# A change to a kernel

A Trainium2 kernel in raw Bass. Each change is traced through the code before it is run; then its result is given, and at the end why.

## The inputs

From the reference program:

~~~python
D_MODEL = 1024
BATCH = 1
SEQ = 128
DEPTH = 2
DEC_BATCH = 1
DEC_SEQ = 256
PAST_LEN = 128
GRID_W = 64
CHUNK = 128
EPS = 1e-6
A_GROUPS = 8
A_GROUP_DIM = 64
A_WIDTH = A_GROUPS * A_GROUP_DIM
B_HEADS = 8
B_QK_DIM = 64
B_V_DIM = 2 * B_QK_DIM
B_QK_WIDTH = B_HEADS * 2 * B_QK_DIM
B_WIDTH = B_HEADS * B_V_DIM
ROPE_THETA = 10000.0
ROPE_AXIS_DIM = B_QK_DIM // 2
ROPE_FREQS = ROPE_AXIS_DIM // 2
C_GROUPS = 4
C_GROUP_DIM = 128
C_WIDTH = C_GROUPS * C_GROUP_DIM
N_BRANCHES = 3
SPLIT_SIZES = (A_WIDTH, A_WIDTH, B_QK_WIDTH, B_QK_WIDTH, B_WIDTH, C_WIDTH, N_BRANCHES * D_MODEL)
IN_COLS = A_WIDTH * 2 + B_QK_WIDTH * 2 + B_WIDTH + C_WIDTH + N_BRANCHES * D_MODEL
N_EXPERTS = 16
N_EXPERT_GROUPS = 4
EXPERTS_PER_GROUP = N_EXPERTS // N_EXPERT_GROUPS
TOP_K = 2
D_EXPERT = 512
kernel_name = "hybrid_flow_prefix_diffattn_gmlp_fnet_moe"
_drawn_inputs = setup_inputs
def setup_inputs(seed: int = 0) -> dict:
    key = jax.random.key(seed)
    ks = iter(jax.random.split(key, 40))
    f32 = jnp.float32
    def nrm(shape, scale=1.0):
        return jax.random.normal(next(ks), shape, f32) * scale
    D = D_MODEL
    return {
        'x_prompt': nrm((BATCH, SEQ, D)),
        'x_sample': nrm((DEC_BATCH, DEC_SEQ, D)),
        'cache_k': nrm((DEC_BATCH, DEPTH, PAST_LEN, B_HEADS, 2 * B_QK_DIM)),
        'cache_v': nrm((DEC_BATCH, DEPTH, PAST_LEN, B_HEADS, B_V_DIM)),
        'c': nrm((DEC_BATCH, D)),
        'c_ctx': nrm((D,)),
        'w_mod': nrm((DEPTH, D, 6 * D), 0.1 * D ** -0.5),
        'b_mod': nrm((DEPTH, 6 * D), 0.02),
        'norm1_w': 1.0 + nrm((DEPTH, D), 0.02),
        'norm2_w': 1.0 + nrm((DEPTH, D), 0.02),
        'w_in': nrm((DEPTH, D, IN_COLS), D ** -0.5),
        'a_norm_w': 1.0 + nrm((DEPTH, A_WIDTH), 0.02),
        'a_w_s': nrm((DEPTH, A_GROUPS, CHUNK, CHUNK), CHUNK ** -0.5),
        'a_b_s': 1.0 + nrm((DEPTH, A_GROUPS, CHUNK), 0.1),
        'q_norm_w': 1.0 + nrm((DEPTH, B_QK_DIM), 0.02),
        'k_norm_w': 1.0 + nrm((DEPTH, B_QK_DIM), 0.02),
        'lambda_qk': nrm((DEPTH, 4, B_QK_DIM), 0.1),
        'subln_w': 1.0 + nrm((DEPTH, B_V_DIM), 0.02),
        'w_br_a': nrm((DEPTH, A_WIDTH, D), A_WIDTH ** -0.5),
        'w_br_b': nrm((DEPTH, B_WIDTH, D), B_WIDTH ** -0.5),
        'w_br_c': nrm((DEPTH, C_WIDTH, D), C_WIDTH ** -0.5),
        'w_out': nrm((DEPTH, D, D), D ** -0.5),
        'router_w': nrm((D, N_EXPERTS), D ** -0.5),
        'router_b': nrm((N_EXPERTS,), 0.01),
        'w_e_gate': nrm((DEPTH, N_EXPERTS, D, D_EXPERT), D ** -0.5),
        'w_e_up': nrm((DEPTH, N_EXPERTS, D, D_EXPERT), D ** -0.5),
        'w_e_down': nrm((DEPTH, N_EXPERTS, D_EXPERT, D), D_EXPERT ** -0.5),
    }
def setup_inputs(seed=0):
    import zlib
    import numpy as np
    out = dict(_drawn_inputs(seed))
    spreads = {}
    factors = {'cache_k': 3.346,
     'cache_v': 2.938,
     'norm1_w': 2.834,
     'norm2_w': 8.0,
     'a_norm_w': 8.0,
     'a_b_s': 8.0,
     'q_norm_w': 8.0,
     'k_norm_w': 2.8,
     'lambda_qk': 8.0,
     'subln_w': 8.0,
     'router_b': 6.254}
    for name, (base, spread) in spreads.items():
        noise = np.random.default_rng([zlib.crc32(name.encode()), seed]).standard_normal(out[name].shape)
        drawn = base * np.exp(spread * noise) if base else spread * noise
        out[name] = __import__('jax').numpy.asarray(drawn.astype(out[name].dtype))
    for name, factor in factors.items():
        out[name] = (out[name] * factor).astype(out[name].dtype)
    return out
~~~

## The kernel

This version passes the check below. Parts that the changes do not touch are left out, as marked.

~~~python
import math
import concourse.bass as bass
from concourse import mybir
F32 = mybir.dt.float32
F32R = mybir.dt.float32r
I32 = mybir.dt.int32
ACT = mybir.ActivationFunctionType
ALU = mybir.AluOpType
AX = mybir.AxisListType
P = 128
DEPTH = 2
D = 1024
NT = 3
T = NT * P
KD = D // P
W = 512
IN_COLS = 7680
HEADS = 8
MAPS = 2
DQ = 64
EPS = 1e-6
# ... lines 22 to 27 stand in the diff
MOD_FRONT = (0, 1, 2, 3)
MOD_DENSE = (6, 7, 8, 9)
# ... lines 30 to 42 left out
USES = [("in", b, 0, 4) for b in W_IN_ORDER]
# ... lines 44 to 54 left out
def lay_stream():
    chunks, low, counts, dense, moe = [], [], {}, [], []
# ... lines 57 to 64 left out
        for half in range(2):
# ... lines 66 to 101 left out
BR_USES = [u for u, use in enumerate(USES) if use[0] == "br"]
# ... lines 103 to 111 left out
R_YA = R_SV + 4
AUX = R_YA + 4
# ... lines 114 to 129 stand in the diff
    yc_hi=4, yc_ready=4, dft_copied=4,
    qk_sumsq=6, qk_summed=6, qk_meansq=2, qk_root=2, qk_normed=1, rope_ready=1,
# ... lines 132 to 136 left out
    logit_acc=1, logit_copied=1, score_done=1, mask_done=1, slot_acc=1, slot_done=1, flag_ready=1,
# ... lines 138 to 149 left out
SLOT_BASE = 0
def build(nc, io):
    sems = {}
    def sem(name):
        if name not in sems:
            sems[name] = nc.alloc_semaphore(name)
        return sems[name]
    def at(name, l, k):
        return l * PER[name] + CREDIT.get(name, 0) + k
    top = [(nc.sbuf_base + 63) // 64 * 64]
    def place(name, shape, dt, offset=None):
        size = 4 * math.prod(shape[1:])
        if offset is None:
            offset = top[0]
            top[0] += (size + 31) // 32 * 32
        return nc.alloc_sbuf_tensor_at(name, shape, dt, offset=offset)
    def room(size):
        offset = top[0]
        top[0] += size
        return offset
    x = place("x", [P, NT, D], F32)
# ... lines 171 to 177 stand in the diff
    assert 4 * KD * T == 4 * (RING_MOE - RING) * 2 * W
    wxh = place("wxh", [P, RING_MOE, 2, W], F32R, wh_at)
    wxl = place("wxl", [P, RING_MOE, 2, W], F32R, wl_at)
    gbc_at = top[0]
# ... lines 182 to 184 left out
    r_ya, r_yc, r_kc, r_z = room(12288), room(12288), room(8192), room(14336)
    uv = place("uv", [P, NT, 2 * W], F32, r_uv)
    merged = place("merged", [P, NT, D], F32, r_uv)
    xn = place("xn", [P, NT, D], F32, r_uv)
    qk = place("qk", [P, HEADS, 2, NT, P], F32, r_qk)
    ybT = place("ybT", [P, HEADS, 2, T], F32R, r_qk)
    modrow = place("modrow", [P, 2, W], F32, r_vv)
    brow = place("brow", [1, 4, W], F32, r_vv + 4096)
    own = [place("own0", [P, 4, W], F32, r_ya), place("own1", [P, 4, W], F32, r_ya + 8192),
# ... lines 194 to 200 stand in the diff
    gs_last = place("gs_last", [P, NT, W], F32, r_yc + 6144)
    yaT = place("yaT", [P, 2, 4, T], F32R, r_ya)
    ycT = place("ycT", [P, 2, 4, T], F32R, r_yc)
    mT = place("mT", [P, 2, KD, T], F32R, r_ya)
# ... lines 205 to 226 left out
    h2 = place("h2", [P, NT, D], F32, r_qk)
# ... lines 228 to 236 left out
    rt = place("rt", [P, 8, 192], F32, r_z)
    ident = place("ident", [P, P], F32)
    tri = place("tri", [P, 2, P], F32, r_kc + 7168)
# ... lines 240 to 246 stand in the diff
    rank_tri = place("rank_tri", [P, EG, EG], F32)
    sel2 = place("sel2", [P, 2], F32)
    selb = place("selb", [P, 2, P], F32)
    rope0 = place("rope0", [P, 2, 2, P], F32, r_yc + 9216)
# ... lines 251 to 258 stand in the diff
    mcol = place("mcol", [P, 32], F32)
    qkn = place("qkn", [P, 2, MAPS, DQ], F32)
# ... lines 261 to 263 left out
    scl = place("scl", [P, 2, KD, 2], F32)
    shf = place("shf", [P, 2, KD, 2], F32)
# ... lines 266 to 269 left out
    es = place("es", [P, 2, 3, MAPS], F32)
    er = place("er", [P, 3, MAPS], F32)
# ... lines 272 to 278 stand in the diff
    assert top[0] <= nc.sbuf_usable_end, (top[0], nc.sbuf_usable_end)
    ps = nc.alloc_psum_tensor("ps", [P, 8, W], F32)
    h2_rows = nc.dram_tensor("h2_rows", (T, ROW), F32).ap()
# ... lines 282 to 288 left out
    class Chain:
        def __init__(self, eng, name):
            self.eng, self.sem, self.n = eng, nc.alloc_semaphore(name), 0
        def link(self, ins):
            self.n += 1
            ins.then_inc(self.sem, 1)
            self.eng.wait_ge(self.sem, self.n)
# ... lines 296 to 434 left out
    def tensor_program(pe):
# ... lines 436 to 442 left out
        def transpose(out, in_, **kw):
            n = in_.shape[0]
            return pe.transpose(out, in_, ident[0:n, 0:n])
# ... lines 446 to 476 left out
        def gates_before(l, n, g):
            return 2 * GATE_BLOCKS.index((l, n)) + g
# ... lines 479 to 487 left out
        def block_columns(blocks, n):
            i = [m for _, m in blocks].index(n)
            turn_columns(blocks[i][0], n, i % 2, 5, 8 * n)
        def block_gate(blocks, n, g, bank=2):
            i = [m for _, m in blocks].index(n)
            l = blocks[i][0]
            pe.wait_ge(sem("gate_done"), gates_before(l, n, g))
            spread_gate(l, n, i % 2, bank, g)
# ... lines 496 to 506 left out
        for l in range(DEPTH):
            def aux_start(r):
                if r >= 2:
                    pe.wait_ge(sem("aux_free"), at("aux_free", l, r - 1))
                return ps[:, 6 + r % 2, :]
            def norm_round(which, r0, k):
                out = ps[:, 6 + (r0 + k) % 2, :]
                if k < 2:
                    aux_start(r0 + k)
                elif k % 2 == 0:
                    pe.wait_ge(sem("full_even"), at("full_even", l, (which * KD + k) // 2))
                else:
                    pe.wait_ge(sem("full_odd"), at("full_odd", l, (which * KD + k - 1) // 2))
                for t in range(NT):
                    if k == 0:
                        pe.wait_ge(sem("xn_done"), at("xn_done", l, which * NT + t + 1))
                    last = transpose(out[:, t * P:(t + 1) * P], xn[:, t, k * P:(k + 1) * P])
                last.then_inc(sem("aux_ready"), 1)
# ... lines 525 to 529 left out
            pe.wait_ge(sem("col_ready"), at("col_ready", l, 1))
# ... lines 531 to 552 left out
                                    pe.wait_ge(sem("hT_ready"), at("hT_ready", l, k + 1))
# ... lines 554 to 600 left out
                    out_mm(t, 3).then_inc(sem("out_tile"), 1)
                pe.wait_ge(sem("out_tile"), at("out_tile", l, NT))
# ... lines 603 to 607 left out
                    pe.wait_ge(sem("aux_free"), at("aux_free", l, R_DFT))
# ... lines 609 to 640 left out
                    pe.wait_ge(sem("gate_done"), gates_before(l, 4, 1))
                    spread_gate(l, 5, 1, 0, 1)
                elif p == 67:
                    pe.wait_ge(sem("gate_done"), gates_before(l, 5, 2))
# ... lines 645 to 658 left out
                last.then_inc(sem("aux_ready"), 1)
                out = aux_start(R_DFT + 3 * g + 1)
                pe.matmul(out[:, 0:256], f_in[:, 0, c], dft_pr[:, :, :].rearrange("p s n -> p (s n)"),
                          start=True, stop=True).then_inc(sem("aux_ready"), 1)
# ... lines 663 to 667 left out
                last.then_inc(sem("aux_ready"), 1)
# ... lines 669 to 675 left out
                last.then_inc(sem("aux_ready"), 1)
# ... lines 677 to 686 left out
                last.then_inc(sem("aux_ready"), 1)
# ... lines 688 to 694 left out
                last.then_inc(sem("aux_ready"), 1)
# ... lines 696 to 741 left out
            pe.wait_ge(sem("aux_free"), at("aux_free", l, AUX))
# ... lines 743 to 763 left out
            for h in range(HEADS):
# ... lines 765 to 776 left out
                last.then_inc(sem("aux_ready"), 1)
            pump(4)
            for k in range(KD):
# ... lines 780 to 785 left out
                last.then_inc(sem("aux_ready"), 1)
            pump(PAIRS_OUT - 2)
            pe.wait_ge(sem("out_evac"), at("out_evac", l, 1))
            blocks = beside_router(l)
            more = l + 1 < DEPTH
            def part(n, half):
                block_part(blocks, n, half)
            if more:
                part(0, 0)
                part(0, 1)
                part(1, 0)
                part(1, 1)
            else:
# ... lines 799 to 881 stand in the diff
                    last = pe.matmul(out, pick[:, k % 2, t, :], tokens_r[:, t, :], start=t == 0, stop=t == NT - 1)
# ... lines 883 to 933 left out
                pe.wait_ge(sem("gate_done"), gates_before(l, 11, 2))
            def expert(e, k):
# ... lines 936 to 962 left out
                for i in range(4):
                    down_pair(e, HEAD + i + (0 if last else 8), i)
                    if i == 0 and pairs and not last:
# ... lines 966 to 986 stand in the diff
            expert_loop(pe, expert)
# ... lines 988 to 1028 left out
    def scalar_program(act):
        chain = Chain(act, "act_chain")
        link = chain.link
# ... lines 1032 to 1056 left out
        def gate_row(l, n, bank, g):
            act.wait_ge(sem("gate_acc"), 2 * GATE_BLOCKS.index((l, n)) + g + 1)
            act.activation(gbc[:, n // 10, g, (n % 2) * W:(n % 2 + 1) * W], ps[:, bank, :], ACT.Copy
                           ).then_inc(sem("gate_done"), 1)
# ... lines 1061 to 1064 left out
        def block_row(blocks, n):
            i = [m for _, m in blocks].index(n)
            if i >= 2 and blocks[i - 2][1] not in GATES:
                act.wait_ge(sem("col_acc"), COL_BLOCKS.index(blocks[i - 2]) + 1)
            mod_row(*blocks[i], i % 2, i % 2)
# ... lines 1070 to 1077 left out
        for dst, src in first_loads():
# ... lines 1079 to 1087 left out
        for l in range(DEPTH):
# ... lines 1089 to 1124 left out
                act.wait_ge(sem("aux_ready"), at("aux_ready", l, r + 1))
# ... lines 1126 to 1129 left out
                act.wait_ge(sem("aux_ready"), at("aux_ready", l, r0 + k + 1))
                act.wait_ge(sem("col_ready"), at("col_ready", l, which + 1))
                if k > 1:
                    act.wait_ge(sem("hT_ready"), at("hT_ready", l, which * KD + k - 1))
# ... lines 1134 to 1136 left out
                ins.then_inc(sem("full_odd"), 1)
# ... lines 1138 to 1140 left out
                act.activation(hTh[:, k, :], full[:, k % 2, :], ACT.Copy).then_inc(sem("hT_hi"), 1)
            def norm_pair(which, r0, k):
                norm_full(which, r0, k + 1)
                norm_hi(which, k)
                norm_hi(which, k + 1)
# ... lines 1146 to 1150 left out
            def evac(u):
                kind, which, half, _ = USES[u]
                act.wait_ge(sem("pair_used"), use_end(l, u))
                base = bank_of(u)
                src = ps[:, base:base + NT, :]
# ... lines 1156 to 1169 left out
                elif which < 6:
                    s, h0 = (which - 2) // 2, 4 * (which % 2)
                    for t in range(NT):
                        ins = act.activation(qk[:, h0:h0 + 4, s, t, :],
                                             ps[:, base + t, :].rearrange("p (h d) -> p h d", h=4), ACT.Copy)
                    ins.then_inc(sem("in_evac"), 1)
                else:
                    c = (which - 6) * W
                    act.activation(vv[:, :, c:c + W], src, ACT.Copy).then_inc(sem("in_evac"), 1)
            base = DENSE0[l]
# ... lines 1180 to 1194 left out
                               ).then_inc(sem("qk_root"), 1)
            hi_to(6)
# ... lines 1197 to 1205 stand in the diff
            hi_to(10)
            mod_row(l, 7, 1, 7)
# ... lines 1208 to 1379 left out
            blocks = beside_router(l)
            more = l + 1 < DEPTH
# ... lines 1382 to 1384 left out
            for t in range(NT):
# ... lines 1386 to 1429 stand in the diff
                if isinstance(e, int) and e == 0 and q < RING:
                    act.wait_ge(sem("pair_used"), MOE0[l] - (MOE0[l] - 1 - q) % RING)
                elif not (isinstance(e, int) and e == 0 and q < RING_MOE):
# ... lines 1433 to 1446 left out
            def out_hi(k, pair):
                act.wait_ge(sem("pair_used"), pair)
                act.activation(oes[k % 2][:, 0, :].rearrange("p (b n) -> p b n", b=2), ps[:, 4:6, :], ACT.Identity,
                               scale=slot_gate[:, k % 4:k % 4 + 1]).then_inc(sem("out_hi"), 1)
# ... lines 1451 to 1517 left out
    def gpsimd_program(pool):
        def low_parts(first, end):
            for p in range(first, end):
                if LOW[p][0] == "lo_pool":
                    pool.wait_ge(sem("hi_done"), p + 1)
# ... lines 1523 to 1528 stand in the diff
            def fetch_rows(e, k):
                pool.wait_ge(sem("idx_ready"), at("idx_ready", l, 1) + e)
                pool.indirect_dma_start(xg[:, k % 2, :], None, h2_rows[:, :],
                                        bass.IndirectOffsetOnAxis(ap=slot_index[:, k % 4:k % 4 + 1], axis=0),
                                        bounds_check=last_row, oob_is_err=False).then_inc(sem(f"gathered{k % 2}"), 16)
            pool.wait_ge(sem("h2_out"), at("h2_out", l, 16 * (NT + 1)))
            for e in range(NE):
                fetch_rows(e, e)
    def vector_program(dve):
        chain = Chain(dve, "dve_chain")
        link = chain.link
        dve.sem_inc(sem("x_ready"), 1)
        def columns(l, i):
# ... lines 1542 to 1552 left out
            dve.tensor_tensor(scl[:, i, :, :], scl[:, i, :, :], by_group(8 * i), ALU.mult).then_inc(sem("col_ready"), 1)
            dve.wait_ge(sem("col_ready"), at("col_ready", l, 1 + i))
        for l in range(DEPTH):
# ... lines 1556 to 1570 left out
                dve.tensor_scalar(xn[:, t, :], x[:, t, :], st[:, 9 + t:10 + t], None, ALU.mult).then_inc(sem("xn_done"), 1)
            def norm_cols(which, r0):
                def low(j):
                    dve.wait_ge(sem("hT_hi"), at("hT_hi", l, which * KD + j + 1))
                    dve.sem_inc(sem("aux_free"), 1)
                    dve.tensor_tensor(hTl[:, j, :], full[:, j % 2, :], hTh[:, j, :].bitcast(F32), ALU.subtract
                                      ).then_inc(sem("hT_ready"), 1)
                for k in range(0, KD, 2):
                    r = r0 + k
                    dve.wait_ge(sem("aux_ready"), at("aux_ready", l, r + 1))
                    if k:
                        dve.wait_ge(sem("hT_ready"), at("hT_ready", l, which * KD + k - 1))
                    for g, c in ((0, slice(0, P)), (1, slice(P, T))):
                        ins = dve.tensor_scalar(full[:, 0, c], aux(r)[:, c], scl[:, which, k, g:g + 1],
                                                shf[:, which, k, g:g + 1], ALU.mult, ALU.add)
                    ins.then_inc(sem("full_even"), 1)
                    if k:
                        low(k - 1)
                    low(k)
                low(KD - 1)
# ... lines 1591 to 1593 left out
                                  ).then_inc(sem("aux_free"), 1)
                dve.wait_ge(sem("aux_free"), at("aux_free", l, r + 1))
# ... lines 1596 to 1635 left out
            def turned(s):
# ... lines 1637 to 1640 left out
                for t in range(NT):
# ... lines 1642 to 1650 left out
                    else:
                        for j in range(2):
                            src = v.rearrange("p h (a j c) -> p h a j c", j=2, c=16)[:, :, :, 1 - j, :]
                            dst = ropetmp[:, :, :].rearrange("p h (a j c) -> p h a j c", j=2, c=16)[:, :, :, j, :]
                            sn = rope[:, s, t - 1, 1, :].rearrange("p (a j c) -> p a j c", j=2, c=16)[:, :, j, :]
                            ins = dve.tensor_tensor(dst, src, sn.unsqueeze(1).to_broadcast([P, HEADS, 4, 16]), ALU.mult)
# ... lines 1657 to 1661 left out
                        ins = dve.tensor_tensor(v, v, ropetmp[:, :, :], ALU.add)
                        if s == 1 and t == NT - 1:
                            ins.then_inc(sem("qk_normed"), 1)
                        else:
                            link(ins)
                    yield
            def some(steps, n):
# ... lines 1669 to 1678 stand in the diff
                r = R_DFT + 3 * g
                dve.wait_ge(sem("aux_ready"), at("aux_ready", l, r + 1))
                if g:
                    dve.wait_ge(sem("aux_ready"), at("aux_ready", l, r))
                dve.tensor_copy(spec[:, :, P:T], aux(r).rearrange("p (s n) -> p s n", s=2)
                                ).then_inc(sem("aux_free"), 1)
                dve.wait_ge(sem("aux_ready"), at("aux_ready", l, r + 2))
                dve.tensor_copy(spec[:, :, 0:P], aux(r + 1)[:, 0:256].rearrange("p (s n) -> p s n", s=2)
                                ).then_inc(sem("aux_free"), 1)
                dve.wait_ge(sem("aux_free"), at("aux_free", l, r + 2))
                dve.sem_inc(sem("dft_copied"), 1)
# ... lines 1690 to 1698 left out
            for i in range(2):
                r = R_WS + i
                dve.wait_ge(sem("aux_ready"), at("aux_ready", l, r + 1))
                dve.tensor_copy(wsT[:, 4 * i:4 * i + 4, :], aux(r).rearrange("p (g n) -> p g n", g=4)
                                ).then_inc(sem("aux_free"), 1)
# ... lines 1704 to 1709 left out
            for t in range(NT):
                ins = dve.scalar_tensor_tensor(uv[:, t, W:2 * W], uv[:, t, W:2 * W], st[:, 9 + t:10 + t],
# ... lines 1712 to 1715 left out
            for i in range(4):
                r = R_SV + i
                dve.wait_ge(sem("aux_ready"), at("aux_ready", l, r + 1))
                for j in range(2):
                    g = 2 * i + j
                    u = uv[:, :, g * 64:(g + 1) * 64]
                    ins = dve.scalar_tensor_tensor(u, aux(r)[:, j * 192:(j + 1) * 192].rearrange("p (t c) -> p t c", t=NT),
                                                   scol[:, 16 + g:17 + g], u, ALU.add, ALU.mult)
                ins.then_inc(sem("aux_free"), 1)
            dve.wait_ge(sem("aux_free"), at("aux_free", l, R_SV + 4))
# ... lines 1726 to 1803 left out
                                         ALU.mult, ALU.subtract).then_inc(sem("aux_free"), 1)
                dve.wait_ge(sem("aux_free"), at("aux_free", l, r + 1))
# ... lines 1806 to 1810 left out
                                         ALU.mult, ALU.subtract).then_inc(sem("aux_free"), 1)
                dve.wait_ge(sem("aux_free"), at("aux_free", l, r + 1))
# ... lines 1813 to 1820 left out
            def add_out(half, t):
                c = slice(half * W, (half + 1) * W)
                ins = dve.tensor_tensor(gs[:, t, :], ps[:, 3 * half + t, :], gbc[:, 0, min(t, 1), c], ALU.mult)
                if t == NT - 1:
                    ins.then_inc(sem("out_evac"), 1)
                    dve.wait_ge(sem("out_evac"), at("out_evac", l, 1 + half))
                else:
                    link(ins)
                dve.tensor_tensor(x[:, t, c], x[:, t, c], gs[:, t, :], ALU.add).then_inc(sem(("x_half", "x_mid")[half]), 1)
# ... lines 1830 to 1835 left out
            dve.wait_ge(sem("out_tile"), at("out_tile", l, 1))
# ... lines 1837 to 1839 left out
            dve.wait_ge(sem("out_tile"), at("out_tile", l, 2))
            add_out(1, 1)
            tile_mean(NT + 1)
            dve.wait_ge(sem("out_tile"), at("out_tile", l, 3))
            add_out(1, 2)
# ... lines 1845 to 1851 stand in the diff
            link(dve.tensor_tensor(sb.rearrange("p (t e) -> p t e", t=NT), s_r[:, :, :],
                                   rb[:, :].unsqueeze(1).to_broadcast([P, NT, NE]), ALU.add))
# ... lines 1854 to 1865 left out
            link(dve.tensor_scalar(selv, rank, 2.0, None, ALU.is_lt))
            link(dve.tensor_tensor(wgt, selv, sb, ALU.mult))
# ... lines 1868 to 1874 stand in the diff
            link(dve.tensor_tensor(wgt, s_r[:, :, :].rearrange("p t e -> p (t e)"), m48, ALU.mult))
            link(dve.tensor_reduce(den[:, 0:3], wgt.rearrange("p (t e) -> p t e", t=NT), AX.X, ALU.add))
            link(dve.reciprocal(den[:, 3:6], den[:, 0:3]))
            dve.tensor_tensor(gate[:, :, :], wgt.rearrange("p (t e) -> p t e", t=NT),
# ... lines 1879 to 1888 stand in the diff
                if q % PAIRS_EXPERT in POOL_Q:
                    return
                dve.wait_ge(sem("hi_done"), used_at(l, e, q))
                dve.tensor_tensor(wxl[:, q % RING_MOE, :, :], raw[:, expert_chunk(l, 0, q)[0], :, :],
                                  wxh[:, q % RING_MOE, :, :].bitcast(F32), ALU.subtract).then_inc(sem("lo_dve"), 1)
            def make_pick(e, k):
                for t in range(NT):
                    ins = dve.tensor_scalar(pick[:, k % 2, t, :], iota[:, 0:P], slot[:, t, bass.ds(e, 1)], None, ALU.is_equal)
                ins.then_inc(sem("pick_ready"), 1)
            def slot_rows(e, k, out):
                dve.wait_ge(sem("idx_acc"), at("idx_acc", l, 1) + e)
                dve.tensor_scalar(slot_index[:, k % 4:k % 4 + 1], out, float(NO_TOKEN), None, ALU.add)
                dve.tensor_scalar(slot_token[:, k % 4:k % 4 + 1], out, float(NO_TOKEN), None, ALU.add).then_inc(sem("idx_ready"), 1)
# ... lines 1902 to 1906 left out
            def combine(count, c, write=False):
# ... lines 1908 to 1912 left out
                else:
                    dve.tensor_tensor(dst, ps[:, 6 + c % 2, :], dst, ALU.add).then_inc(sem("comb_done"), 1)
# ... lines 1915 to 2005 left out
            def turn(e, b):
# ... lines 2007 to 2021 left out
                for t in range(NT):
                    ins = dve.tensor_scalar(pick1[:, t, :], iota[:, 0:P], cnt[:, 2 + t:3 + t], None, ALU.is_equal)
# ... lines 2024 to 2043 left out
                for c in range(6):
                    t, half = c // 2, c % 2
                    dst = y[:, t, half * W:(half + 1) * W]
                    wait_pe(OVER_PE["part"] + c)
# ... lines 2048 to 2051 left out
            def add_moe(t):
                link(dve.tensor_tensor(y[:, t, :], y[:, t, :], gbc[:, 1, min(t, 1), :], ALU.mult))
                dve.tensor_tensor(x[:, t, :], x[:, t, :], y[:, t, :], ALU.add).then_inc(sem("x_ready"), 1)
# ... lines 2055 to 2066 left out
        ]
    def const_loads():
# ... lines 2069 to 2075 stand in the diff
    N_CONST = len(const_loads())
    with nc.Block() as block:
# ... lines 2078 to 2087 left out
def tables():
# ... lines 2089 to 2096 left out
    t["t_rank_tri"] = np.broadcast_to((j[None, :] < j[:, None]).astype(f), (P, EG, EG)).copy()
    rows = np.zeros((P, 2), f)
    rows[0::32, 0] = 1
# ... lines 2100 to 2106 stand in the diff
    cos, sin = np.cos(ang), np.sin(ang)
    c = np.stack([cos, cos], 2).reshape(2 * P, 64)
    s = np.stack([-sin, sin], 2).reshape(2 * P, 64)
# ... lines 2110 to 2121 left out
def kernel(**inputs):
# ... lines 2123 to 2126 left out
    arrays, io = {}, {}
# ... lines 2128 to 2130 left out
    for name, a in arrays.items():
        io[name] = nc.dram_tensor(name, a.shape, F32, kind="ExternalInput").ap()
    for name, shape in _OUTS:
        io[name] = nc.dram_tensor(name, shape, F32, kind="ExternalOutput").ap()
# ... lines 2135 to 2137 left out
~~~

## The check

Each version is built for the chip and then run in the instruction-level simulator with its race detector on. The run must end, and the outputs must be finite and agree with the reference within bounds. A version can fail by a data race, a semaphore race, a deadlock, NaN or inf, wrong values, a read of memory that it has not written, or a refusal by the build. The simulator fills memory that was never written with NaN and refuses most reads of bytes that still belong to an earlier tile. The race detector takes semaphore waits and drains, with what follows from them, as order. Queue order serves between TensorE's matmuls and transposes, except in the row-tile case below; on another engine it does not order a compute instruction's write after an earlier compute instruction's read, whatever the distance. It also counts as data races, when nothing orders them, two engines on one PSUM bank and 32-partition quadrant, reads included; two matmuls from different row tiles of one tiling mode into one bank and quadrant; and two Pool instructions in which different Q7 cores both read or both write the same 16 partitions, the cores being counted from each operand's start partition. A wait on an engine's compute instruction covers its earlier compute instructions. Most reads of SBUF or PSUM bytes last written under another tensor's name are refused, padding included.

## Change 1, to the kernel above

~~~diff
--- before.py
+++ after.py
@@ -22,6 +22,7 @@
 NE = 16
 EG = 4
 RAW = 6
+FILL = (2, 2, 2, 3, 8)
 RING = 3
 RING_MOE = 6
 LAM_INIT = [0.8 - 0.6 * math.exp(-0.3 * l) for l in range(DEPTH)]
@@ -114,16 +115,15 @@
 R_YB = AUX
 R_MERGED = R_YB + HEADS
 R_NORM2 = R_MERGED + KD
-R_LOGITS = R_NORM2 + KD
-R_BACK = R_LOGITS + 1
-AUX_ROUNDS = R_BACK + 2 * NT
+AUX_ROUNDS = R_NORM2
 ROW = D + NE
 NO_TOKEN = 2 * T
 COMBINED = 6 * (NE // 2)
 PER = dict(
     col_ready=2,
     x_half=NT, sumhalf=NT, out_tile=NT, sumsq=2 * NT, meansq=2 * NT, root=2 * NT, xn_done=2 * NT,
-    full_even=KD, full_odd=KD, hT_hi=2 * KD, hT_ready=2 * KD,
+    full_even=KD // 2, full_odd=KD // 2, hT_hi=KD, hT_ready=KD,
+    tile_turned=2 * NT, tile_front=NT, tile_back=NT, tok_acc=1, back_acc=2 * NT, row_copied=2 * NT,
     aux_ready=AUX_ROUNDS, aux_free=AUX_ROUNDS,
     in_evac=N_IN, gate_evac=3 * 6, br_evac=3 * 6, out_evac=2,
     v_sumsq=1, v_meansq=1, v_root=1, vn_done=1, ya_tok=1, ya_hi=4, ya_ready=4,
@@ -171,7 +171,9 @@
     raw = place("raw", [P, RAW, 2, W], F32)
     wh_at = top[0]
     wh = place("wh", [P, RING, 2, W], F32R)
+    h_at = top[0]
     hTh = place("hTh", [P, KD, T], F32R)
+    hT = place("hT", [P, NT, KD, P], F32, h_at)
     wl_at = top[0]
     wl = place("wl", [P, RING, 2, W], F32R)
     hTl = place("hTl", [P, KD, T], F32R)
@@ -194,7 +196,7 @@
            place("own2", [P, 4, W], F32, r_kc), place("own3", [P, 4, W], F32, side)]
     own += [place(f"own{4 + i}", [P, 4, W], F32, r_qk + 8192 * i) for i in range(3)]
     junk2 = place("junk2", [P, 2, W], F32, r_z + 8192)
-    logT = place("logT", [2 * NE, T], F32, r_z + 6144)
+    logT = place("logT", [P, T], F32, r_z + 6144)
     vv = place("vv", [P, NT, D], F32, r_vv)
     f_in = place("f_in", [P, NT, W], F32, r_f)
     gs = place("gs", [P, NT, W], F32, r_f)
@@ -240,7 +242,6 @@
     iota = place("iota", [P, T], F32, r_f + 4096)
     tokens = place("tokens", [P, NT, 2], F32, r_yc + 11264)
     tokens_r = place("tokens_r", [P, NT, 2], F32R)
-    ident_r = place("ident_r", [P, P], F32R)
     slot_token = place("slot_token", [P, 4], F32)
     slot_index = place("slot_index", [P, 4], I32)
     slot_gate = place("slot_gate", [P, 4], F32)
@@ -251,8 +252,8 @@
     crow = place("crow", [16, P], F32, r_yc + 7168)
     cs = place("cs", [P, KD, 32], F32)
     rw = place("rw", [P, KD, NE], F32, r_yc + 7680)
-    rwhl = place("rwhl", [P, KD, 2 * NE], F32R)
-    eye2 = place("eye2", [2 * NE, NE], F32)
+    rw32 = place("rw32", [P, KD, 2 * NE], F32)
+    eye4 = place("eye4", [P, NE], F32)
     rb = place("rb", [P, NE], F32)
     srow = place("srow", [57, P], F32, r_z + 12288)
     scol = place("scol", [P, 57], F32)
@@ -272,7 +273,7 @@
     subc = place("subc", [P, 1], F32)
     s_r = place("s_r", [P, NT, NE], F32)
     slot = place("slot", [P, NT, NE], F32)
-    mask = place("mask", [P, NT, NE], F32)
+    mask = place("mask", [P, NT + 1, NE], F32)
     gate = place("gate", [P, NT, NE], F32)
     cnt = place("cnt", [P, 8], F32)
     flag = place("flag", [P, 2], I32)
@@ -799,83 +800,101 @@
                 part(10, 0)
                 part(10, 1)
                 part(11, 0)
-            def logits(k):
-                pe.wait_ge(sem("hT_ready"), at("hT_ready", l, KD + k + 1))
-                if k == 0:
+            def turn_tile(t):
+                base = 2 if t == 1 else 6
+                if t == 0:
+                    pe.wait_ge(sem("aux_free"), at("aux_free", l, AUX_ROUNDS))
+                if t == 2:
+                    pe.wait_ge(sem("tile_front"), at("tile_front", l, 1))
+                    pe.wait_ge(sem("tile_back"), at("tile_back", l, 1))
+                pe.wait_ge(sem("xn_done"), at("xn_done", l, NT + t + 1))
+                for k in range(KD):
+                    last = transpose(ps[:, base + k // 4, k % 4 * P:(k % 4 + 1) * P], xn[:, t, k * P:(k + 1) * P])
+                    if k % 4 == 3:
+                        last.then_inc(sem("tile_turned"), 1)
+            def logits(t):
+                if t == 0:
+                    pe.wait_ge(sem("out_evac"), at("out_evac", l, 2))
                     pe.wait_ge(sem("rw_ready"), 1)
-                    pe.wait_ge(sem("const_r"), 2)
-                pe.matmul(ps[0:2 * NE, 4, 0:T], rwhl[:, k, :], hTh[:, k, :], start=k == 0, stop=False)
-                last = pe.matmul(ps[0:NE, 4, 0:T], rwhl[:, k, 0:NE], hTl[:, k, :], start=False, stop=k == KD - 1)
-                if k == KD - 1:
+                for half in range(2):
+                    name = ("tile_front", "tile_back")[half]
+                    pe.wait_ge(sem(name), at(name, l, t + 1))
+                    for j in range(4):
+                        last = pe.matmul(ps[32 * j:32 * j + 32, 4, t * P:(t + 1) * P], rw32[:, 4 * half + j, :],
+                                         hT[:, t, 4 * half + j, :], start=half == 0, stop=half == 1)
+                if t == NT - 1:
                     last.then_inc(sem("logit_acc"), 1)
-            norm_round(1, R_NORM2, 0)
-            norm_round(1, R_NORM2, 1)
-            pe.wait_ge(sem("out_evac"), at("out_evac", l, 2))
+            def token_logits():
+                pe.wait_ge(sem("logit_copied"), at("logit_copied", l, 1))
+                for t in range(NT):
+                    last = pe.matmul(ps[:, 4, t * NE:(t + 1) * NE], logT[:, t * P:(t + 1) * P], eye4[:, :], start=True, stop=True)
+                last.then_inc(sem("tok_acc"), 1)
+            def back(t):
+                base = 6 if t == 1 else 2
+                if t < 2:
+                    pe.wait_ge(sem("tile_front"), at("tile_front", l, t + 2))
+                    pe.wait_ge(sem("tile_back"), at("tile_back", l, t + 2))
+                for half in range(2):
+                    if t == 2:
+                        pe.wait_ge(sem("row_copied"), at("row_copied", l, half + 1))
+                    for i in range(4):
+                        last = transpose(ps[:, base + half, i * P:(i + 1) * P], hT[:, t, 4 * half + i, :])
+                    last.then_inc(sem("back_acc"), 1)
+            def counts():
+                out = ps[:, 4, :]
+                pe.wait_ge(sem("mask_done"), at("mask_done", l, 1))
+                pe.wait_ge(sem("tri_in"), 16 * (l + 1))
+                m64 = mask[:, :, :].rearrange("p t e -> p (t e)")
+                pe.matmul(out[:, 0:64], tri[:, 0, :], m64, start=True, stop=False)
+                for d in range(1, NT + 1):
+                    last = pe.matmul(out[:, d * NE:64], tri[:, 1, :], m64[:, 0:64 - d * NE], start=False, stop=d == NT)
+                last.then_inc(sem("slot_acc"), 1)
+            def spin(n, bank):
+                for _ in range(n):
+                    pe.matmul(ps[:, bank, 0:2 * P], ident[:, :], selb[:, :, :].rearrange("p a n -> p (a n)"), start=True, stop=True)
             if more:
+                turn_tile(0)
+                turn_tile(1)
+                turn_tile(2)
+                part(2, 0)
+                logits(0)
                 turn_small(l + 1)
                 block_columns(blocks, 0)
-            for k in range(KD):
-                if k + 2 < KD:
-                    norm_round(1, R_NORM2, k + 2)
-                logits(k)
-                if more:
-                    if k == 1:
-                        part(2, 0)
-                    elif k == 2:
-                        block_columns(blocks, 1)
-                    elif k == 3:
-                        part(2, 1)
-                    elif k == 5:
-                        part(3, 0)
-                elif k == 3:
-                    part(11, 1)
-            if more:
+                logits(1)
+                part(2, 1)
+                logits(2)
+                block_columns(blocks, 1)
+                part(3, 0)
+                token_logits()
+                back(0)
+                back(1)
+                part(3, 1)
+                back(2)
                 block_columns(blocks, 2)
-            out = aux_start(R_LOGITS)
-            pe.wait_ge(sem("logit_copied"), at("logit_copied", l, 1))
-            for t in range(NT):
-                last = pe.matmul(out[:, t * NE:(t + 1) * NE], logT[:, t * P:(t + 1) * P], eye2[:, :], start=True, stop=True)
-            last.then_inc(sem("aux_ready"), 1)
-            if more:
-                part(3, 1)
+                counts()
+                part(10, 0)
+                block_columns(blocks, 3)
             else:
-                block_gate(blocks, 10, 0)
-            def back(i):
-                t, half = i // 2, i % 2
-                out = aux_start(R_BACK + i)
-                for k in range(4):
-                    for s, src in enumerate((hTh, hTl)):
-                        last = pe.matmul(out[:, k * P:(k + 1) * P], src[:, 4 * half + k, t * P:(t + 1) * P], ident_r[:, :],
-                                         start=s == 0, stop=s == 1)
-                last.then_inc(sem("aux_ready"), 1)
-            for i in range(6):
-                back(i)
-                if more:
-                    if i == 1:
-                        block_columns(blocks, 3)
-                    elif i == 3:
-                        part(10, 0)
-                elif i == 2:
-                    block_gate(blocks, 10, 1)
-                elif i == 5:
-                    block_gate(blocks, 11, 0)
-            out = ps[:, 3, :]
-            pe.wait_ge(sem("out_evac"), at("out_evac", l, 2))
-            pe.wait_ge(sem("mask_done"), at("mask_done", l, 1))
-            pe.wait_ge(sem("tri_in"), 16 * (l + 1))
-            for t in range(NT):
-                for s in range(t + 1):
-                    pe.matmul(out[:, t * NE:(t + 1) * NE], tri[:, 0 if s == t else 1, :], mask[:, s, :],
-                              start=s == 0, stop=s == t)
-            for s in range(NT):
-                last = pe.matmul(out[:, NT * NE:(NT + 1) * NE], tri[:, 1, :], mask[:, s, :],
-                                 start=s == 0, stop=s == NT - 1)
-            last.then_inc(sem("slot_acc"), 1)
-            if more:
-                part(10, 1)
-                block_gate(blocks, 10, 0)
-            else:
-                block_gate(blocks, 11, 1)
+                spin(FILL[0], 5)
+                turn_tile(0)
+                spin(FILL[1], 5)
+                turn_tile(1)
+                turn_tile(2)
+                part(11, 1)
+                logits(0)
+                logits(1)
+                block_gate(blocks, 10, 0, 0)
+                logits(2)
+                block_gate(blocks, 10, 1, 0)
+                token_logits()
+                back(0)
+                back(1)
+                block_gate(blocks, 11, 0, 1)
+                back(2)
+                block_gate(blocks, 11, 1, 1)
+                spin(FILL[2], 5)
+                counts()
+                spin(FILL[3], 5)
             def token_sums(e, k, out):
                 pe.wait_ge(sem("pick_ready"), at("pick_ready", l, 1) + e)
                 for t in range(NT):
@@ -966,21 +985,23 @@
                         combine(e * 3 + (5 - 6), 5, (0, 1))
                     if i == 1 and is_expert(e, NE - 2):
                         turn_act(NE - 1)
-            pe.wait_ge(sem("aux_free"), at("aux_free", l, AUX_ROUNDS))
+            pe.wait_ge(sem("row_copied"), at("row_copied", l, 2 * NT))
             token_sums(0, 0, ps[:, 6, 0:2])
             token_sums(1, 1, ps[:, 7, 0:2])
             if more:
+                part(10, 1)
+                block_gate(blocks, 10, 0)
                 part(11, 0)
                 block_gate(blocks, 10, 1)
+                part(11, 1)
+                pe.wait_ge(sem("gate_done"), gates_before(l, 11, 0))
+            else:
+                spin(FILL[4], 5)
+                pe.wait_ge(sem("gate_done"), gates_before(l, 11, 2))
             pe.wait_ge(sem("slot_done"), at("slot_done", l, 1))
             rows_landed(0, 0)
             for half in range(2):
                 turn_rows(0, half, 3 + half).then_inc(sem("X_acc"), 1)
-            if more:
-                part(11, 1)
-                pe.wait_ge(sem("gate_done"), gates_before(l, 11, 0))
-            else:
-                pe.wait_ge(sem("gate_done"), gates_before(l, 11, 2))
             if l + 1 < DEPTH:
                 pe.wait_ge(sem("col_ready"), at("col_ready", l + 1, 1))
             head()
@@ -1197,9 +1218,9 @@
             evac(0)
             if l == 0:
                 act.wait_ge(sem("const_in"), 16 * N_CONST)
-                act.activation(rwhl[:, :, 0:NE], rw[:, :, :], ACT.Copy).then_inc(sem("rw_hi"), 1)
-                act.activation(tokens_r[:, :, :], tokens[:, :, :], ACT.Copy).then_inc(sem("const_r"), 1)
-                act.activation(ident_r[:, :], ident[:, :], ACT.Copy).then_inc(sem("const_r"), 1)
+                act.wait_ge(sem("rw_zero"), 2)
+                act.activation(tokens_r[:, :, :], tokens[:, :, :], ACT.Copy)
+                act.activation(rw32[:, :, 0:NE], rw[:, :, :], ACT.Copy).then_inc(sem("rw_ready"), 1)
             hi_to(7)
             mod_row(l, 6, 0, 6)
             own_load(l, 7)
@@ -1386,44 +1407,55 @@
                 half_squares(1, t)
                 tile_root(NT + t)
             act.dma_start(iota[:, :], io["t_iota"]).then_inc(sem("iota_in"), 16)
+            act.wait_ge(sem("col_ready"), at("col_ready", l, 2))
+            def tile_front(t):
+                base, g = 2 if t == 1 else 6, min(t, 1)
+                act.wait_ge(sem("tile_turned"), at("tile_turned", l, 2 * t + 1))
+                for k in range(4):
+                    ins = act.activation(hT[:, t, k, :], ps[:, base, k * P:(k + 1) * P], ACT.Identity,
+                                         scale=scl[:, 1, k, g:g + 1], bias=shf[:, 1, k, g:g + 1])
+                ins.then_inc(sem("tile_front"), 1)
+            def row_copy(i):
+                t, half = i // 2, i % 2
+                base = 6 if t == 1 else 2
+                act.wait_ge(sem("back_acc"), at("back_acc", l, i + 1))
+                act.activation(h2[:, t, half * W:(half + 1) * W], ps[:, base + half, :], ACT.Copy).then_inc(sem("row_copied"), 1)
+                if half:
+                    act.wait_ge(sem("row_copied"), at("row_copied", l, i + 1))
+                    act.dma_start(h2_rows[t * P:(t + 1) * P, 0:D], h2[:, t, :]).then_inc(sem("h2_out"), 16)
+            tile_front(0)
+            block_row(blocks, 0 if more else 10)
+            tile_front(1)
+            if more:
+                block_row(blocks, 1)
+            tile_front(2)
+            if not more:
+                block_row(blocks, 11)
+                gate_row(l, 10, 0, 0)
             warm(l, ACT.Sigmoid)
-            for n in (0, 1) if more else (10,):
-                block_row(blocks, n)
-            for k in range(0, KD, 2):
-                norm_pair(1, R_NORM2, k)
-                if k == 4:
-                    block_row(blocks, 2 if more else 11)
-            act.wait_ge(sem("logit_acc"), at("logit_acc", l, 1))
-            act.activation(logT[:, :], ps[0:2 * NE, 4, 0:T], ACT.Copy).then_inc(sem("logit_copied"), 1)
-            act.wait_ge(sem("aux_ready"), at("aux_ready", l, R_LOGITS + 1))
-            act.activation(s_r[:, :, :].rearrange("p t e -> p (t e)"), ps[:, 6 + R_LOGITS % 2, 0:NT * NE], ACT.Sigmoid
+            if more:
+                block_row(blocks, 2)
+            else:
+                gate_row(l, 10, 0, 1)
+            act.wait_ge(sem("tok_acc"), at("tok_acc", l, 1))
+            act.activation(s_r[:, :, :].rearrange("p t e -> p (t e)"), ps[:, 4, 0:NT * NE], ACT.Sigmoid
                            ).then_inc(sem("score_done"), 1)
             warm(l, ACT.Silu)
-            act.wait_ge(sem("score_done"), at("score_done", l, 1))
-            act.sem_inc(sem("aux_free"), 1)
+            for i in range(4):
+                row_copy(i)
             if more:
                 block_row(blocks, 3)
             else:
-                gate_row(l, 10, 2, 0)
-            for i in range(2 * NT):
-                r = R_BACK + i
-                t, half = i // 2, i % 2
-                act.wait_ge(sem("aux_ready"), at("aux_ready", l, r + 1))
-                ins = act.activation(h2[:, t, half * W:(half + 1) * W], ps[:, 6 + r % 2, :], ACT.Copy)
-                ins.then_inc(sem("aux_free"), 1)
-                if half:
-                    act.wait_ge(sem("aux_free"), at("aux_free", l, r + 1))
-                    act.dma_start(h2_rows[t * P:(t + 1) * P, 0:D], h2[:, t, :]).then_inc(sem("h2_out"), 16)
-                if not more and i == 3:
-                    gate_row(l, 10, 2, 1)
+                gate_row(l, 11, 1, 0)
+            row_copy(4)
+            row_copy(5)
             act.wait_ge(sem("gate_ready"), at("gate_ready", l, 1))
             act.dma_start(h2_rows[:, D:ROW].rearrange("(t p) e -> p t e", p=P), gate[:, :, :]).then_inc(sem("h2_out"), 16)
             if more:
                 block_row(blocks, 10)
                 gate_row(l, 10, 2, 0)
             else:
-                gate_row(l, 11, 2, 0)
-                gate_row(l, 11, 2, 1)
+                gate_row(l, 11, 1, 1)
             def expert_hi(e, q):
                 place, value = expert_chunk(l, e, q)
                 act.wait_ge(landed[place], value)
@@ -1523,6 +1555,8 @@
                     pool.tensor_tensor(wl[:, p % RING, :, :], raw[:, PAIR_CHUNK[p] % RAW, :, :],
                                        wh[:, p % RING, :, :].bitcast(F32), ALU.subtract).then_inc(sem("lo_pool"), 1)
         pool.memset(cs[:, :, :], 0.0).then_inc(sem("cs_zero"), 1)
+        pool.memset(rw32[:, :, :], 0.0).then_inc(sem("rw_zero"), 1)
+        pool.memset(mask[:, NT, :], 0.0).then_inc(sem("rw_zero"), 1)
         for l in range(DEPTH):
             low_parts(DENSE0[l], MOE0[l])
             last_row = pool.to_reg(T - 1)
@@ -1669,10 +1703,6 @@
                 for _ in range(n):
                     next(steps, None)
             dve.wait_ge(sem("rope_ready"), at("rope_ready", l, 1))
-            if l == 0:
-                dve.wait_ge(sem("rw_hi"), 1)
-                dve.tensor_tensor(rwhl[:, :, NE:2 * NE], rw[:, :, :], rwhl[:, :, 0:NE].bitcast(F32), ALU.subtract
-                                  ).then_inc(sem("rw_ready"), 1)
             sums(0)
             q_steps = turned(0)
             for g in range(4):
@@ -1845,7 +1875,17 @@
             tile_rows(NT + 1)
             tile_mean(NT + 2)
             tile_rows(NT + 2)
-            norm_cols(1, R_NORM2)
+            def tile_back(t):
+                base, g = 2 if t == 1 else 6, min(t, 1)
+                dve.wait_ge(sem("tile_turned"), at("tile_turned", l, 2 * t + 2))
+                for k in range(4):
+                    ins = dve.tensor_scalar(hT[:, t, 4 + k, :], ps[:, base + 1, k * P:(k + 1) * P], scl[:, 1, 4 + k, g:g + 1],
+                                            shf[:, 1, 4 + k, g:g + 1], ALU.mult, ALU.add)
+                ins.then_inc(sem("tile_back"), 1)
+            for t in range(NT):
+                tile_back(t)
+            dve.wait_ge(sem("logit_acc"), at("logit_acc", l, 1))
+            dve.tensor_copy(logT[:, :], ps[:, 4, 0:T]).then_inc(sem("logit_copied"), 1)
             dve.wait_ge(sem("score_done"), at("score_done", l, 1))
             sb, selv, gt, eq = rt[:, 0, 0:48], rt[:, 1, 0:48], rt[:, 2, :], rt[:, 3, :]
             rank, pair, grank, wgt, den = rt[:, 4, 0:48], rt[:, 5, 0:12], rt[:, 5, 16:28], rt[:, 6, 0:48], rt[:, 7, 0:6]
@@ -1868,7 +1908,7 @@
             link(dve.tensor_reduce(pair, wgt.rearrange("p (g i) -> p g i", i=EG), AX.X, ALU.add))
             ranks(pair, grank, NT)
             link(dve.tensor_scalar(grank, grank, 1.0, None, ALU.is_lt))
-            m48 = mask[:, :, :].rearrange("p t e -> p (t e)")
+            m48 = mask[:, 0:NT, :].rearrange("p t e -> p (t e)")
             dve.tensor_tensor(m48.rearrange("p (g i) -> p g i", i=EG), selv.rearrange("p (g i) -> p g i", i=EG),
                               grank.unsqueeze(2).to_broadcast([P, 12, EG]), ALU.mult).then_inc(sem("mask_done"), 1)
             dve.wait_ge(sem("mask_done"), at("mask_done", l, 1))
@@ -1879,10 +1919,10 @@
                               den[:, 3:6].unsqueeze(2).to_broadcast([P, NT, NE]), ALU.mult).then_inc(sem("gate_ready"), 1)
             dve.wait_ge(sem("gate_ready"), at("gate_ready", l, 1))
             dve.wait_ge(sem("slot_acc"), at("slot_acc", l, 1))
-            link(dve.scalar_tensor_tensor(slot[:, :, :].rearrange("p t e -> p (t e)"), ps[:, 3, 0:48], SLOT_BASE + 1.0, m48,
+            link(dve.scalar_tensor_tensor(slot[:, :, :].rearrange("p t e -> p (t e)"), ps[:, 4, 0:48], SLOT_BASE + 1.0, m48,
                                           ALU.add, ALU.mult))
             link(dve.tensor_scalar(slot[:, :, :], slot[:, :, :], -1.0, None, ALU.add))
-            link(dve.tensor_reduce(cnt[:, 0:1], ps[:, 3, 48:64], AX.X, ALU.max))
+            link(dve.tensor_reduce(cnt[:, 0:1], ps[:, 4, 48:64], AX.X, ALU.max))
             dve.tensor_scalar(flag[:, 0:1], cnt[:, 0:1], float(P - SLOT_BASE), None, ALU.is_gt).then_inc(sem("flag_ready"), 1)
             dve.sem_inc(sem("slot_done"), 1)
             def expert_lo(e, q):
@@ -2069,7 +2109,7 @@
         return [
             (tokens[:, :, :], io["t_tokens"]),
             (rank_tri[:, :, :], io["t_rank_tri"]), (selb[:, :, :], io["t_selb"]),
-            (eye2[:, :], io["t_eye2"]),
+            (eye4[:, :], io["t_eye4"]),
             (rw[:, :, :], io["router_w"].rearrange("(k p) e -> p k e", p=P)),
             (rb[:, :], io["router_b"].rearrange("(a e) -> a e", a=1).broadcast_to([P, NE])),
         ]
@@ -2100,7 +2140,7 @@
     rows[1::32, 1] = 1
     t["t_sel2"] = rows
     t["t_selb"] = np.repeat(rows[:, :, None], P, 2)
-    t["t_eye2"] = np.concatenate([np.eye(NE, dtype=f)] * 2)
+    t["t_eye4"] = np.tile(np.eye(2 * NE, NE, dtype=f), (4, 1))
     n = np.arange(2 * P)
     freq = (np.float32(10000.0) ** (-np.arange(16, dtype=f) / f(16))).astype(f)
     ang = np.stack([(n // 64).astype(f)[:, None] * freq, (n % 64).astype(f)[:, None] * freq], 1)
~~~

### Trace

**Step 1. The diff, hunk by hunk.**
- Constants: `FILL`. `AUX_ROUNDS = R_NORM2`. `full_even`, `full_odd`, `hT_hi` and `hT_ready` are halved. New counts are `tile_turned`, `tile_front`, `tile_back`, `tok_acc`, `back_acc` and `row_copied`.
- Placement: `hT` over `hTh`; `logT` has 128 partitions; `ident_r` is gone; `rwhl` becomes `rw32`, `eye2` becomes `eye4`; `mask` gains a fourth block.
- Tensor program: `turn_tile` on banks 6/7, 2/3, 6/7; `logits`, `token_logits` and `counts` on bank 4; `back` on 2/3, 6/7, 2/3; `spin` on bank 5. The head's parts and gates are reordered.
- Scalar program: `rw32` and `tokens_r` copies, `tile_front`, `row_copy`, and gate rows on banks 0 and 1.
- Pool: two memsets with `rw_zero`.
- Vector program: the `rwhl` low part is gone; `tile_back`, the `logT` copy, and slot reads from bank 4.
- Tables: `t_eye4`.

**Step 2. Space and constants.** `hT` is 3·8·128·4 = 12288 bytes and `hTh` is 8·384·4 = 12288, so they coincide. `logT` keeps 1536 bytes a partition, from 6144 to 7680 in `r_z`, after `rt` (8·192·4 = 6144) and before `junk2` at 8192. `ident_r` frees 512 bytes and `mask` adds 64, so space shrinks.

**Step 3. Is the new router sum right?** Half 0, j=0..3, multiplies chunk j into partitions 32j..32j+31; half 1 adds chunk 4+j. `rw32` has 32 columns, 16 of them zero, so all 128 partitions of `logT` are defined. `eye4` is `np.eye(32,16)` tiled four times, [128,16], so `token_logits` sums the four quadrants.
The Trainium skill's PSUM page says a starting matmul clears written-bits over its whole bank and quadrants, keeping data. `logits(t)` finishes both halves before `logits(t+1)` starts, so no open group loses its bits. The four outputs are column tiles over full K, not different row tiles.

**Step 4. Who writes `rw32` and `mask[:, NT, :]`?** Pool memsets both and reaches `rw_zero` 2. ACT waits `rw_zero` 2, then copies `rw` and increments `rw_ready`; PE waits `rw_ready` 1 in `logits(0)`. That carries both memsets, and `tokens_r`, the earlier ACT instruction, to PE. DVE writes only `mask[:, 0:NT, :]`.

**Step 5. Is `counts` the same cumulative count?** Columns 0:64 get tri 0 against all four blocks. d=1 writes 16:64 from blocks 0..2, d=2 writes 32:64, d=3 writes 48:64. Block t gets its own tri-0 term plus tri 1 over earlier blocks; block 3 gets tri 1 over all three. Same values as before, on bank 4. Bank 4's scores were read before `score_done`, hence before `mask_done`, which PE awaits.

**Step 6. Transposes of the tiles.** Tile 0 gives `tile_turned` 1, 2; tile 1 gives 3, 4; tile 2 gives 5, 6. ACT waits 2t+1 for the first bank and DVE 2t+2 for the second, so the readers use separate banks.
Tile 2 reuses 6/7 after `tile_front` 1 and `tile_back` 1. Tile 0 waits `aux_free` for all remaining rounds. Tile 1 uses banks 2 and 3: bank 2 is covered by `out_evac` 1, and bank 3 by `xn_done` NT+2, which DVE reaches after `add_out(1, 0)`, whose multiply goes through `link`.

**Step 7. Back transposes.** `back(0)` on 2/3 waits front and back 2; `back(1)` on 6/7 waits 3; `back(2)` waits `row_copied` 1 and 2 per half. `token_sums` waits `row_copied` 6. ACT reaches each copy after `tok_acc`, whose PE inputs precede the back passes, so no cycle appears. `expert_hi` comes after `row_copy(5)`, hence after PE's last `hT` reads.

**Step 8. Gate rows in the last layer.** PE issues 10/0 and 10/1 on bank 0, then 11/0 and 11/1 on bank 1. ACT reads them in that order, with 10/1 before its `tok_acc` wait, and PE issues 10/1 before `token_logits`. No mutual wait.

**Step 9. `spin` on bank 5: who else is there?** In the last layer PE runs `pe.wait_ge(sem("out_evac"), at("out_evac", l, 1))`, then `part(10, 0)`, `part(10, 1)`, `part(11, 0)`, then `spin(FILL[0], 5)`: two matmuls into `ps[:, 5, 0:256]`, with no wait inside `spin`.
Bank 5 is `3 * half + t` with half=1, t=2: `add_out(1, 2)` has DVE read `ps[:, 5, :]`. That read ends at `out_evac` 2, and PE holds only value 1, meaning half 0. The first PE wait for 2 is in `logits(0)`, after both early spins.

**Step 10. Could another wait close it?** After the first spin, `turn_tile(0)` waits `xn_done` NT+1, made by `tile_rows(NT)`. The printed DVE sequence ends `add_out(1, 1)`, `tile_mean(NT + 1)`, wait `out_tile` 3, `add_out(1, 2)`, `tile_rows(NT + 1)`. `tile_rows(NT)` is not among the printed lines after it, so it seems to lie earlier, and `spin(FILL[1], 5)` is equally uncovered. `turn_tile(1)`'s `xn_done` NT+2 does cover the read, but follows the spins.
The body of `block_part` is left out; a wait there on something following `add_out(1, 2)` is not shown. The blocks use banks 0 and 1, which need only `out_evac` 1.
The matmul would also replace the half-1 output of tile 2 in columns 0..255 if it came first. Order is missing both for the data and for the bank, which the PSUM page says two engines must not share in one quadrant.

**Step 11. Later spins.** `spin(FILL[2], 5)` onward follow `logits(0)` and its `out_evac` 2, so they are covered. The layer with `more` has no spin, and its bank-5 `block_columns` comes after `logits(0)`.

**Step 12. `h2` against `own4`/`own5`.** `row_copy` writes `r_qk`, shared with the own weights, and `part(3, 1)` now comes after `back(1)`. Whether block 3 uses an own slot is left out, so nothing is claimed.

**Step 13. Weighing.** Buffers, sums and semaphore counts close. The first two `spin` calls in layer 1 write bank 5 while DVE's read of the last projection tile is unordered by any printed wait. The forecast is a data race there; only an unseen wait in `block_part` would save it.

Verdict before the run: it fails with a data race (chance of passing: 21 in 100).

### Result

The version failed with a data race.

~~~text
PsumBankConflict: PSUM bank conflict (core 0): PE WRITE(ps) and the earlier DVE READ(ps) both use PSUM bank 5, partitions 0-31, and nothing orders them: the earlier instruction is DVE instruction #1138 and engine PE is only synchronized with DVE instructions through #1127.
Prior Instruction I-16953 : DVE TensorTensor wait:S[out_tile]>=6 out=[dt.float32@gs_77_set+1024:[[1536, 128], [1, 512]]] in=[dt.float32@ps_set+2560:[[4096, 128], [1, 512]], dt.float32@gbc_58_set+1536:[[4096, 128], [1, 512]]] op=AluOpType.mult  update:S[out_evac]++1
Current Instruction I-8794 :  PE Matmult out=[dt.float32@ps_set+2560:[[4096, 128], [1, 256]]] in=[dt.float32@selb_127_set:[[256, 128], [1, 256]], dt.float32@ident_117_set:[[128, 128], [1, 128]]] start_tensor_calc=True stop_tensor_calc=True tile_size=(128, 128) tile_position=(0, 0) 
~~~

## Trying a fix

Step 9 found this fault. DVE instruction #1138, waiting `out_tile` 6, is layer 1's `add_out(1, 2)` reading bank 5; the 256-column PE write is an early `spin`, synchronized only through #1127. The first two spins need a released bank: bank 2, covered by `out_evac` 1.

~~~diff
--- before.py
+++ after.py
@@ -876,7 +876,7 @@
                 block_columns(blocks, 3)
             else:
-                spin(FILL[0], 5)
+                spin(FILL[0], 2)
                 turn_tile(0)
-                spin(FILL[1], 5)
+                spin(FILL[1], 2)
                 turn_tile(1)
                 turn_tile(2)
~~~

DVE's last half-0 read of bank 2 is counted by `out_evac` 1, which PE has awaited, and ACT reads the bank only after `turn_tile(1)` overwrites it behind the spins in TensorE order. The later spins follow `out_evac` 2 and stay on bank 5. No count or space changes. The remaining risk is a second fault in the last layer's unexercised tail, such as its gate rows or expert start. Chance of passing: 83 in 100.

The patched version passed the check.

The pass confirms that bank 2 was free for both early spins and that no second fault the check can see lay behind the first; the patched version was not run on a chip. The patch cures the fault. It adds no wait and keeps both spins in place with their lengths, so it gives up nothing of the change. The message named one matmul, and neither spin's move was tested alone.

## Why change 1 failed

The rule is the check's: two engines on one PSUM bank and 32-partition quadrant need an order, reads included. Before the change, the printed last-layer code had no bank 5 writer between PE's wait for `out_evac` 1 and its wait for `out_evac` 2. The PSUM page says such overlap raises an error and spoils reads; if the matmul came first it would also overwrite projection data. A run on a chip could end with that error and wrong numbers (not run).

The trace in hindsight. Steps 9 and 10 decided it. Step 10 says "The printed DVE sequence ends" with `tile_rows(NT + 1)`; the printed lines go on to `tile_mean(NT + 2)` and `tile_rows(NT + 2)`. The finding does not depend on it.

The result settles the doubt about a hidden wait in `block_part`: nothing ordered the read. Whether `xn_done` for tile 0 covers the read rested on left-out lines, as did step 6 on `add_out(1, 0)` and step 12 on the own slots.

To carry over. When filler matmuls are added to a PSUM bank, find the last access, read or write, that another engine makes to that bank in the quadrants they write. Check that a wait which the TensorE program has already passed covers that access, directly or through other waits. Here the earlier half's count of the same semaphore did not.
